# A change to a kernel

A Trainium2 kernel in Tile for eight cores. Each change is traced through the code before it is run; then its result is given, and at the end why.

## The inputs

From the reference program:

~~~python
D_MODEL = 2048
BATCH = 1
SEQ = 256
DEPTH = 1
SB_HEADS = 4
SB_HEAD_DIM = 256
SB_WIDTH = SB_HEADS * SB_HEAD_DIM
Q_BLOCK = 128
K_BLOCK = 128
GM_GROUPS = 4
GM_CHUNK = 128
GM_WIDTH = 512
GM_GROUP_DIM = GM_WIDTH // GM_GROUPS
S5_WIDTH = 512
S5_GROUP_DIM = 16
S5_GROUPS = S5_WIDTH // S5_GROUP_DIM
S5_STATE = 64
S5_DT_MIN = 1e-3
S5_DT_MAX = 1e-1
N_BRANCH = 3
MEM_LEN = 256
X_HEADS = 4
X_HEAD_DIM = 128
X_WIDTH = X_HEADS * X_HEAD_DIM
FFN_HIDDEN = ((8 * D_MODEL + 3 * 256 - 1) // (3 * 256)) * 256
RMS_EPS = 1e-6
OFF_Q = SB_WIDTH
OFF_K = OFF_Q + SB_WIDTH
OFF_V = OFF_K + SB_WIDTH
OFF_GM = OFF_V + 2 * GM_WIDTH
OFF_S5 = OFF_GM + S5_WIDTH
N_IN = OFF_S5 + N_BRANCH * D_MODEL
kernel_name = "hybrid_sb_gmlp_s5_gated_block"
~~~

The reference program's inputs, by name, type and shape, before any split over the cores:

~~~text
x: bfloat16 [1, 256, 2048]
mem: bfloat16 [1, 256, 2048]
mix_pre_gain: bfloat16 [1, 2048]
mix_post_gain: bfloat16 [1, 2048]
w_in: bfloat16 [1, 2048, 10752]
gm_v_gain: bfloat16 [1, 512]
gm_w_s: bfloat16 [1, 4, 128, 128]
gm_b_s: bfloat16 [1, 4, 128]
s5_lam_re: bfloat16 [1, 32, 64]
s5_lam_im: bfloat16 [1, 32, 64]
s5_log_dt: bfloat16 [1, 32]
s5_b_re: bfloat16 [1, 32, 64, 16]
s5_b_im: bfloat16 [1, 32, 64, 16]
s5_c_re: bfloat16 [1, 32, 16, 64]
s5_c_im: bfloat16 [1, 32, 16, 64]
s5_d: bfloat16 [1, 512]
s5_w_glu: bfloat16 [1, 512, 1024]
w_br_a: bfloat16 [1, 1024, 2048]
w_br_b: bfloat16 [1, 512, 2048]
w_br_c: bfloat16 [1, 512, 2048]
w_out: bfloat16 [1, 2048, 2048]
xattn_pre_gain: bfloat16 [1, 2048]
xattn_post_gain: bfloat16 [1, 2048]
mem_gain: bfloat16 [1, 2048]
w_xq: bfloat16 [1, 2048, 512]
w_xkv: bfloat16 [1, 2048, 1024]
w_xo: bfloat16 [1, 512, 2048]
ffn_pre_gain: bfloat16 [1, 2048]
ffn_post_gain: bfloat16 [1, 2048]
w_ffn_in: bfloat16 [1, 2048, 11264]
w_ffn_out: bfloat16 [1, 5632, 2048]
~~~

## The kernel

This version passes the check below. Parts that the changes do not touch are left out, as marked.

~~~python
import ml_dtypes
import numpy as np
from concourse import mybir
import concourse.bass as bass
BF = mybir.dt.bfloat16
F32 = mybir.dt.float32
F16 = mybir.dt.float16
ALU = mybir.AluOpType
ACT = mybir.ActivationFunctionType
G = [list(range(8))]
ALL = ("core_a", "core_b", "hbm")
PAIR = ("core_a", "core_b")
D = 2048
EPS = 1e-6
S2048 = float(np.sqrt(2048.0))
TWO_PI_DN = 6.283185
MAGIC = 12582912.0
SHARED = {
    "t2A": ("tu", "sm0", "th0", "x1f"),
    "t2B": ("tk", "sm1", "th1", "n5t"),
    "t2C": ("fs", "sm2", "th2", "x3"),
    "t2D": ("tu2", "sm3", "mg0", "n1t"),
# ... lines 23 to 25 left out
    "c4": ("xq", "yA", "bcA"),
    "c6": ("w_su", "w_kv", "w_2t"),
    "c7": ("xT", "mT", "foA"),
    "c8": ("xown", "w_2_4"),
    "c9": ("w_gv", "xv"),
# ... lines 31 to 54 left out
    "wT": ("hidt",),
    "az": ("mix",),
    "ll": ("sg",),
}
TAGS = {n: t for t, names in SHARED.items() for n in names}
def input_shard_spec():
    return {
        "gm_v_gain": (None, ALL),
        "gm_w_s": (None, PAIR, None, None),
        "gm_b_s": (None, PAIR, None),
        "s5_lam_re": (None, ALL, None),
        "s5_lam_im": (None, ALL, None),
        "s5_log_dt": (None, ALL),
        "s5_b_re": (None, ALL, None, None),
        "s5_b_im": (None, ALL, None, None),
        "s5_c_re": (None, ALL, None, None),
        "s5_c_im": (None, ALL, None, None),
        "s5_d": (None, ALL),
        "w_br_a": (None, None, ALL),
        "w_br_b": (None, None, ALL),
        "w_br_c": (None, None, ALL),
        "w_out": (None, ALL, None),
        "w_xkv": (None, None, ALL),
        "w_ffn_out": (None, ALL, None),
    }
def _tables():
    p = np.arange(128)
    ident = np.eye(128, dtype=np.float32)
# ... lines 83 to 97 left out
def kernel(tc, ins, outs):
    nc = tc.nc
    V, S, P, T, SY = nc.vector, nc.scalar, nc.gpsimd, nc.tensor, nc.sync
# ... lines 101 to 103 left out
    pid = SY.partition_id()
    pid_v = V.partition_id()
    par_v = pid_v % 2
    head = pid // 2
    w_in = ins["w_in"][0].rearrange("(k p) n -> p k n", p=128)
    w_f1 = ins["w_ffn_in"][0].rearrange("(k p) n -> p k n", p=128)
    ET = mybir.EngineType
# ... lines 111 to 114 left out
    ):
        def tile(shape, dt, name, bufs=None):
            return sb.tile(shape, dt, name=name, tag=TAGS.get(name, name))
        def mmt(name):
            return pp.tile([128, 512], F32, name=name, tag="mm", bufs=6)
        def tpt(name, dt=BF):
            return pp.tile([128, 512 if dt == F32 else 1024], dt, name=name, tag="tp", bufs=2)
        def big(shape, name):
            return sb.tile(shape, BF, name=name, tag="big", bufs=9)
        def halves(dst, src, n):
            h = n // 2
            for i in range(2):
                SY.dma_start(out=dst[:, i * h:(i + 1) * h], in_=src[:, i * h:(i + 1) * h])
        xin = [tile([128, D], BF, f"xin{t}") for t in range(2)]
        for t in range(2):
            for hh in range(2):
# ... lines 131 to 133 left out
        S.dma_start(out=const[:], in_=const_d[:, :])
        graw0 = tile([16, 128], BF, "graw0")
        S.dma_start(out=graw0[:], in_=ins["mix_pre_gain"][0].rearrange("(k p) -> k p", p=128))
# ... lines 137 to 145 left out
        with nc.allow_non_contiguous_dma(reason="small parameter loads"):
# ... lines 147 to 155 left out
        SY.dma_start(out=w_su[:, :, 0:64], in_=w_in[:, :, bass.ds(pid * 64 + 4096, 64)])
        SY.dma_start(out=w_su[:, :, 64:128], in_=w_in[:, :, bass.ds(pid * 64 + 3072, 64)])
        w_k = big([128, 16, 256], "w_k")
        w_q = big([128, 16, 256], "w_q")
        w_v = big([128, 16, 256], "w_v")
        w_gv = tile([128, 16, 64], BF, "w_gv")
        halves(w_k, w_in[:, :, bass.ds(head * 256 + 1024, 256)], 16)
        halves(w_q, w_in[:, :, bass.ds(head * 256, 256)], 16)
        maskt = tile([128, 2, 128], BF, "maskt")
        SY.dma_start(out=maskt[:].rearrange("p a b -> p (a b)"), in_=mask_d[bass.ds(pid * 128, 128), :])
        halves(w_v, w_in[:, :, bass.ds(head * 256 + 2048, 256)], 16)
        SY.dma_start(out=w_gv[:], in_=w_in[:, :, bass.ds(pid * 64 + 3584, 64)])
        w_g = []
        for i in range(3):
            w = big([128, 16, 256], f"w_g{i}")
            halves(w, w_in[:, :, bass.ds(pid * 256 + 4608 + i * D, 256)], 16)
            w_g.append(w)
            if i == 0:
                wgl = tile([64, 8, 128], BF, "wgl")
                wglu_src = ins["s5_w_glu"][0].rearrange("(r p) n -> p r n", p=64)
                SY.dma_start(out=wgl[:, :, 0:64], in_=wglu_src[:, :, bass.ds(pid * 64, 64)])
                SY.dma_start(out=wgl[:, :, 64:128], in_=wglu_src[:, :, bass.ds(pid * 64 + 512, 64)])
        graw = tile([112, 128], BF, "graw")
        gnames = ["mix_pre_gain", "mix_post_gain", "xattn_pre_gain", "xattn_post_gain",
                  "mem_gain", "ffn_pre_gain", "ffn_post_gain"]
        for i, g in enumerate(gnames):
            SY.dma_start(out=graw[i * 16:(i + 1) * 16, :], in_=ins[g][0].rearrange("(k p) -> k p", p=128))
        xown = tile([32, D], BF, "xown")
        SY.dma_start(out=xown[:], in_=ins["x"][0, bass.ds(pid * 32, 32), :])
        w_bra = tile([128, 8, 256], BF, "w_bra")
        SY.dma_start(out=w_bra[:], in_=ins["w_br_a"][0].rearrange("(k p) n -> p k n", p=128))
        mem = [sb.tile([128, D], BF, name=f"mem{t}", tag=f"xin{t}") for t in range(2)]
        for t in range(2):
            SY.dma_start(out=mem[t][:], in_=ins["mem"][0, t * 128:(t + 1) * 128, :])
        w_brbc = tile([128, 8, 256], BF, "w_brbc")
        SY.dma_start(out=w_brbc[0:64], in_=ins["w_br_c"][0].rearrange("(k p) n -> p k n", p=64))
        SY.dma_start(out=w_brbc[64:128], in_=ins["w_br_b"][0].rearrange("(k p) n -> p k n", p=64))
        w_o = big([128, 2, D], "w_o")
        halves(w_o, ins["w_out"][0].rearrange("(k p) n -> p k n", p=128), 2)
        w_kv = tile([128, 16, 128], BF, "w_kv")
        halves(w_kv, ins["w_xkv"][0].rearrange("(k p) n -> p k n", p=128), 16)
        w_xq = [big([128, 8, 512], f"w_xq{i}") for i in range(2)]
        for i in range(2):
            halves(w_xq[i], ins["w_xq"][0, i * 1024:(i + 1) * 1024, :].rearrange("(k p) n -> p k n", p=128), 8)
        w_xo = [big([128, 2, D], f"w_xo{i}") for i in range(2)]
        for i in range(2):
            halves(w_xo[i], ins["w_xo"][0, i * 256:(i + 1) * 256, :].rearrange("(k p) n -> p k n", p=128), 2)
        w_1 = []
        for kk in range(4):
            w = big([128, 4, 1408], f"w_f1_{kk}")
            SY.dma_start(out=w[:, :, 704:768], in_=w_f1[:, kk * 4:kk * 4 + 4, bass.ds(pid * 704 + 5632 + 640, 64)])
            for q in range(2):
                ks, qs = slice(q * 2, q * 2 + 2), slice(kk * 4 + q * 2, kk * 4 + q * 2 + 2)
                SY.dma_start(out=w[:, ks, 0:704], in_=w_f1[:, qs, bass.ds(pid * 704, 704)])
                SY.dma_start(out=w[:, ks, 768:1408], in_=w_f1[:, qs, bass.ds(pid * 704 + 5632, 640)])
            w_1.append(w)
        w_2 = []
        w2src = ins["w_ffn_out"][0]
        for i in range(5):
            w = tile([128, D], BF, f"w_2_{i}")
            SY.dma_start(out=w[:], in_=w2src[i * 128:(i + 1) * 128, :])
            w_2.append(w)
        w_2t = tile([64, D], BF, "w_2t")
        SY.dma_start(out=w_2t[:], in_=w2src[640:704, :])
        epsD = tile([128, 1], F32, "epsD")
        V.memset(epsD[:], D * EPS)
        eps1 = tile([128, 1], F32, "eps1")
        V.memset(eps1[:], EPS)
        dummy = tile([128, 1], F32, "dummy")
        ident_b = const[:, 0:128]
# ... lines 226 to 233 left out
        gT0 = tile([128, 16], F32, "gT0")
# ... lines 235 to 237 left out
        prm = tile([128, 24, 2], F32, "prm")
        def pr(i):
            return prm[:, i, :]
        LR, LI, DT, LDT, MAG, TH, PH, KK, PHR, ARE, AIM, DEN, T0, T1, FRE, FIM, XM, T2 = range(18)
        def norm_T(src, gains, nm):
            ssq = tile([128, 4], F32, f"{nm}ssq")
            for t in range(2):
                for hh in range(2):
                    h_ = slice(hh * 1024, (hh + 1) * 1024)
                    junk = sb.tile([128, 1024], BF, name=f"{nm}junk{t}{hh}", tag=f"junk{int((t, hh) == (1, 1))}")
                    if (t, hh) != (1, 1):
                        S.activation(junk[:], src[t][:, h_], ACT.Square, accum_out=ssq[:, 2 * t + hh:2 * t + hh + 1])
                    else:
                        V.scalar_tensor_tensor(junk[:], src[t][:, h_], 1.0, src[t][:, h_], op0=ALU.mult,
                                               op1=ALU.mult, accum_out=ssq[:, 3:4])
            sv = tile([128, 2], F32, f"{nm}sv")
            sq2 = ssq[:].rearrange("p (t h) -> p t h", h=2)
            V.tensor_tensor(sv[:], sq2[:, :, 0], sq2[:, :, 1], op=ALU.add)
            ln_ = tile([128, 2], F32, f"{nm}ln")
            S.activation(ln_[:], sv[:], ACT.Ln, scale=1.0 / D, bias=eps1[:])
            rstd = tile([128, 2], F32, f"{nm}rstd")
            S.activation(rstd[:], ln_[:], ACT.Exp, scale=-0.5)
            xn = [src[t][:].bitcast(F16) for t in range(2)]
            for t in range(2):
                V.tensor_scalar(xn[t], src[t][:], rstd[:, t:t + 1], None, op0=ALU.mult)
            xT = tile([128, 16, 256], F16, f"{nm}T")
            for hh in range(4):
                ps = tpt(f"{nm}tp", F16)
                for t in range(2):
                    for j in range(4):
                        k = hh * 4 + j
                        T.transpose(ps[:, (j * 2 + t) * 128:(j * 2 + t + 1) * 128],
                                    xn[t][:, k * 128:(k + 1) * 128], ident_h[:])
                if hh % 2 == 0:
                    V.tensor_tensor(xT[:, hh * 4:(hh + 1) * 4, :],
                                    ps[:].rearrange("p (a b) -> p a b", a=4),
                                    gains[:, hh * 4:(hh + 1) * 4].unsqueeze(2).to_broadcast([128, 4, 256]),
                                    op=ALU.mult)
                else:
                    for j in range(4):
                        k = hh * 4 + j
                        S.activation(xT[:, k, :], ps[:, j * 256:(j + 1) * 256], ACT.Copy, scale=gains[:, k:k + 1])
            return xT
# ... lines 281 to 284 left out
        P.tensor_scalar(pr(KK), pr(PH), MAGIC, MAGIC, op0=ALU.add, op1=ALU.subtract)
        P.tensor_tensor(pr(PHR), pr(PH), pr(KK), op=ALU.subtract)
# ... lines 287 to 299 left out
        with nc.allow_non_contiguous_dma(reason="small parameter loads"):
# ... lines 301 to 308 left out
        xT = norm_T(xin, gT0, "x")
# ... lines 310 to 337 left out
        V.tensor_tensor(pr(DEN), pr(T0), pr(T1), op=ALU.add)
# ... lines 339 to 343 left out
        V.tensor_tensor(pr(T0), pr(T0), pr(T1), op=ALU.add)
        V.tensor_tensor(pr(LR), pr(LR), pr(LI), op=ALU.subtract)
        V.tensor_tensor(pr(FRE), pr(T0), pr(DEN), op=ALU.mult)
        V.tensor_tensor(pr(FIM), pr(LR), pr(DEN), op=ALU.mult)
        bt = tile([128, 4, 2, 16], F32, "bt")
# ... lines 349 to 387 left out
        psz = mmt("psz")
# ... lines 389 to 404 left out
        pd = [tile([128, 2, 256], BF, f"pd{i}") for i in range(4)]
        def pdm(i, a, b, E=V):
            E.tensor_tensor(pd[i][:].rearrange("p a b -> p (a b)"), a[:], b, op=ALU.mult)
        V.tensor_tensor(sm[0][:], psbr[:], Cf, op=ALU.mult)
# ... lines 409 to 415 left out
        mf = maskt[:].rearrange("p a b -> p (a b)")
        az = tile([128, 256], F32, "az")
        S.activation(az[:], psz[:, 0:256], ACT.Abs)
        S.activation(az[:], az[:], ACT.Exp, scale=-1.0)
        ll = tile([128, 256], F32, "ll")
        S.activation(ll[:], az[:], ACT.Ln, bias=1.0)
        zneg = tile([128, 2, 128], F32, "zneg")
        P.tensor_scalar(zneg[:], maskt[:], 1e30, -1e30, op0=ALU.mult, op1=ALU.add)
        sp = tile([128, 256], F32, "sp")
        V.scalar_tensor_tensor(sp[:], psz[:, 0:256], 0.0, ll[:], op0=ALU.max, op1=ALU.add)
        V.tensor_tensor(sp[:], sp[:], mf, op=ALU.mult)
# ... lines 427 to 449 left out
        psv = [None, None]
        def values(t):
            psv[t] = mmt(f"psv{t}")
            for k in range(16):
                T.matmul(psv[t][:, 0:256], xT[:, k, t * 128:(t + 1) * 128], w_v[:, k, :],
                         start=(k == 0), stop=(k == 15))
            for k in range(16):
                T.matmul(psv[t][:, 256:320], xT[:, k, t * 128:(t + 1) * 128], w_gv[:, k, :],
                         start=(k == 0), stop=(k == 15))
# ... lines 459 to 496 left out
        oa = tile([128, 256], F16, "oa")
# ... lines 498 to 502 left out
        psgt = [None] * 3
        th = [None] * 3
        def gate(i, mt):
            if mt == 0:
                psgt[i] = mmt(f"psgt{i}")
                th[i] = tile([128, 512], F32, f"th{i}")
            o_ = slice(mt * 256, (mt + 1) * 256)
            for k in range(16):
                T.matmul(psgt[i][:, o_], w_g[i][:, k, mt * 128:(mt + 1) * 128], xT[:, k, :],
                         start=(k == 0), stop=(k == 15))
        def gate_act(i, mt):
            o_ = slice(mt * 256, (mt + 1) * 256)
            S.activation(th[i][:, o_], psgt[i][:, o_], ACT.Tanh, scale=0.5)
        gate(0, 0)
        gate_act(0, 0)
        gate(0, 1)
        gate_act(0, 1)
        gtot = tile([128, 2], F32, "gtot")
        gx = tile([128, 2], F32, "gx")
        gi_ = tile([128, 2], mybir.dt.int32, "gi_")
        ga = tile([128, 2], F32, "ga")
        V.tensor_reduce(gtot[:], gssA[:].rearrange("p r t -> p t r"), axis=mybir.AxisListType.X, op=ALU.add)
        V.tensor_scalar(gx[:], gtot[:], 1.0 / 512, EPS, op0=ALU.mult, op1=ALU.add)
        V.tensor_scalar(gi_[:], gx[:].bitcast(mybir.dt.int32), 1, None, op0=ALU.arith_shift_right)
        V.tensor_scalar(gi_[:], gi_[:], -1, 0x5F3759DF, op0=ALU.mult, op1=ALU.add)
        y_ = gi_[:].bitcast(F32)
        for it in range(3):
            V.tensor_tensor(ga[:], y_, y_, op=ALU.mult)
            V.scalar_tensor_tensor(ga[:], ga[:], -0.5, gx[:], op0=ALU.mult, op1=ALU.mult)
            V.scalar_tensor_tensor(gtot[:], ga[:], 1.5, y_, op0=ALU.add, op1=ALU.mult)
            y_ = gtot[:]
# ... lines 534 to 536 left out
        gate_act(1, 0)
# ... lines 538 to 548 left out
        sg = tile([128, 256], F32, "sg")
# ... lines 550 to 552 left out
        bcA = tile([128, 8, 256], F16, "bcA")
        with tc.collective(replica_groups=G, shared_outs=[bcA[:]], sems=1, stream="s5") as cc:
            inc = cc.remote_dma_broadcast_einops(bcA[:], bc_out[:], remote_sem=cc.sems[0], repeat="R p f -> S p R f")
            cc.wait_inc(cc.sems[0], inc, acquire=[bcA[:]])
        gate(1, 1)
        gate_act(1, 1)
        gate(2, 0)
        gate_act(2, 0)
        gate(2, 1)
        gate_act(2, 1)
        gps = tpt("gps")
        T.transpose(gps[:, 0:112], graw[:], ident_b[0:112, 0:112])
        gT = tile([128, 7, 16], F32, "gT")
        S.activation(gT[:].rearrange("p a b -> p (a b)"), gps[:, 0:112], ACT.Copy)
        gS = tile([128, 7, 16], F32, "gS")
        S.activation(gS[:].rearrange("p a b -> p (a b)"), gps[:, 0:112], ACT.Copy, scale=S2048)
# ... lines 569 to 573 left out
        psA, psB, psC = mmt("psA"), mmt("psB"), mmt("psC")
        oAv = oA[:].rearrange("p (h q) (d t) -> p h q d t", q=2, d=2)
        mg = [tile([128, 512], F32, f"mg{i}") for i in range(3)]
        mgT = tile([128, 2, 256], F16, "mgT")
        def branch_a(mt):
            ms, o_ = slice(mt * 128, (mt + 1) * 128), slice(mt * 256, (mt + 1) * 256)
            for kt in range(8):
                T.matmul(psA[:, o_], w_bra[:, kt, ms], oAv[:, kt // 2, :, kt % 2, :], start=(kt == 0), stop=(kt == 7))
            V.scalar_tensor_tensor(mg[0][:, o_], th[0][:, o_], 1.0, psA[:, o_], op0=ALU.add, op1=ALU.mult)
        def branch_bc(mt):
            ms, o_ = slice(mt * 128, (mt + 1) * 128), slice(mt * 256, (mt + 1) * 256)
            for r in range(8):
                T.matmul(psB[:, o_], w_brbc[64:128, r, ms], bcA[64:128, r, :], start=(r == 0), stop=(r == 7))
                T.matmul(psC[:, o_], w_brbc[0:64, r, ms], bcA[0:64, r, :], start=(r == 0), stop=(r == 7))
            V.scalar_tensor_tensor(mg[1][:, o_], th[1][:, o_], 1.0, psB[:, o_], op0=ALU.add, op1=ALU.mult)
            V.scalar_tensor_tensor(mg[2][:, o_], th[2][:, o_], 1.0, psC[:, o_], op0=ALU.add, op1=ALU.mult)
            P.tensor_tensor(mg[0][:, o_], mg[0][:, o_], mg[1][:, o_], op=ALU.add)
            V.tensor_tensor(mgT[:, mt, :], mg[0][:, o_], mg[2][:, o_], op=ALU.add)
# ... lines 592 to 595 left out
        S.activation(dummy[:], epsD[:], ACT.Ln)
        def rs(nm, mm, kts, scale, stream, dt, ident):
            sizes = [4, 4, 4, 2, 2]
            rcv = [sb.tile([128, 8, n * 32], dt, name=f"{nm}rcv{i}", tag=f"rcv{i}" if i < 4 else TAGS[f"{nm}rcv4"]) for i, n in enumerate(sizes)]
            c0 = 0
            with tc.collective(replica_groups=G, shared_outs=[r[:] for r in rcv], sems=5, stream=stream) as cc:
                for pc, n in enumerate(sizes):
                    sname = f"snd{pc}" if pc < 3 else f"{nm}snd{pc}"
                    snd = sb.tile([128, 8, n, 32], dt, name=f"{nm}snd{pc}", tag=TAGS[sname])
                    if pc == 0:
                        banks = [mmt(f"{nm}ps") for _ in range(4)]
                        for kt in range(kts):
                            for i in range(4):
                                mm(banks[i][:, 0:256], i, kt, kt == 0, kt == kts - 1)
                        parts = [(b[:, 0:256], 1) for b in banks]
                    else:
                        parts = []
                        for j in range(n // 2):
                            ps = mmt(f"{nm}ps")
                            for i in range(2):
                                for kt in range(kts):
                                    mm(ps[:, i * 256:(i + 1) * 256], c0 + j * 2 + i, kt, kt == 0, kt == kts - 1)
                            parts.append((ps[:], 2))
                    o = 0
                    for j, (ps, w) in enumerate(parts):
                        src = ps.rearrange("p (c s t) -> p s c t", c=w, s=8)
                        dst = snd[:, :, o:o + w, :]
                        o += w
                        if (j + (pc == 4)) % 2 == 0:
                            V.tensor_scalar(dst, src, scale, None, op0=ALU.mult)
                        else:
                            S.activation(dst, src, ACT.Copy, scale=scale)
                    inc = cc.remote_dma_broadcast_einops(
                        rcv[pc][:], snd[:].rearrange("p s c t -> p s (c t)"), remote_sem=cc.sems[pc],
                        rearrange="R p S f -> S p R f")
                    cc.wait_inc(cc.sems[pc], inc, acquire=[rcv[pc][:]])
                    c0 += n
            return rcv, sizes
        def rs_sum(nm, rcv, sizes, ident):
            acc = mmt(f"{nm}acc")
            c0 = 0
            for pc, n in enumerate(sizes):
                for r in range(8):
                    T.matmul(acc[:, c0 * 32:(c0 + n) * 32], ident, rcv[pc][:, r, :], start=(r == 0), stop=(r == 7))
                c0 += n
            return acc
        HV = [(V, slice(0, 256), slice(0, 8)), (V, slice(256, 512), slice(8, 16))]
        def sumsq(src, nm):
            sq = sb.tile([128, 16, 32], BF, name=f"{nm}sq", tag="cc_")
            ps = mmt(f"{nm}ss")
            for _, o_, c_ in HV:
                S.activation(sq[:, c_, :].rearrange("p a b -> p (a b)"), src[:, o_], ACT.Square)
            for k in range(16):
                T.matmul(ps[:, 0:32], ones_b[:], sq[:, k, :], start=(k == 0), stop=(k == 15))
            l_ = sb.tile([128, 32], F32, name=f"{nm}l", tag="nl")
            S.activation(l_[:], ps[:, 0:32], ACT.Ln, bias=epsD[:])
            r = sb.tile([128, 32], F32, name=f"{nm}r", tag="nr")
            S.activation(r[:], l_[:], ACT.Exp, scale=-0.5)
            return r
        def gb(gi, c_):
            return gS[:, gi, c_].unsqueeze(2).to_broadcast([128, 8, 32])
        def v3(ap):
            return ap.rearrange("p (a b) -> p a b", b=32)
        def post(acc, gi, res, nm, x_):
            t_ = tile([128, 512], F32, f"{nm}t")
            r = sumsq(acc, nm)
            for _, o_, c_ in HV:
                V.tensor_tensor(v3(t_[:, o_]), v3(acc[:, o_]), gb(gi, c_), op=ALU.mult)
            rb = r[:].unsqueeze(1).to_broadcast([128, 8, 32])
            for E, o_, c_ in HV:
                E.tensor_tensor(v3(t_[:, o_]), v3(t_[:, o_]), rb, op=ALU.mult)
                E.tensor_tensor(x_[:, o_], t_[:, o_], res[:, o_], op=ALU.add)
        def mm_out(ps, c, kt, start, stop):
            T.matmul(ps, w_o[:, kt, c * 128:(c + 1) * 128], mgT[:, kt, :], start=start, stop=stop)
        rcv, sizes = rs("e2", mm_out, 2, 0.5, "rs", F16, ident_h[:])
        mT = norm_T(mem, gT[:, 4, :], "m")
        pskv = mmt("pskv")
        for k in range(16):
            T.matmul(pskv[:, 0:256], w_kv[:, k, :], mT[:, k, :], start=(k == 0), stop=(k == 15))
# ... lines 675 to 680 left out
        acc1 = rs_sum("e2", rcv, sizes, ident_h[:])
# ... lines 682 to 685 left out
        for _, o_, c_ in HV:
# ... lines 687 to 696 left out
        for h in range(4):
# ... lines 698 to 710 left out
        xv = tile([128, 2, 4, 128], F16, "xv")
# ... lines 712 to 719 left out
        V.reciprocal(xsum[:], xsum[:])
# ... lines 721 to 757 left out
        S.activation(dummy[:], epsD[:], ACT.Silu)
        def h3k(k):
            return h3A[k // 4][:].rearrange("p r (c t) -> p r c t", c=4)[:, :, k % 4, :]
        hid = tile([128, 5, 256], BF, "hid")
        hidt = tile([64, 256], BF, "hidt")
        rfl = r4A[:].rearrange("p r t -> p (r t)")
        for mi, m in enumerate([0, 5, 1, 2, 3, 4]):
            ps = mmt("psf")
            gu = sb.tile([128, 512], F32, name=f"gu{m}", tag=f"t2{'DF'[mi % 2]}")
            sl = sb.tile([128, 256], F32, name=f"sl{m}", tag=["zm", "sp"][mi % 2])
            if m < 5:
                for half in range(2):
                    for k in range(16):
                        T.matmul(ps[:, half * 256:(half + 1) * 256],
                                 w_1[k // 4][:, k % 4, half * 768 + m * 128:half * 768 + m * 128 + 128], h3k(k),
                                 start=(k == 0), stop=(k == 15))
                    V.tensor_tensor(gu[:, half * 256:(half + 1) * 256], ps[:, half * 256:(half + 1) * 256], rfl, op=ALU.mult)
# ... lines 775 to 777 left out
            else:
                for k in range(16):
# ... lines 780 to 783 left out
                V.tensor_tensor(hidt[:], sl[0:64, :], gu[0:64, 256:512], op=ALU.mult)
        def mm_f2(ps, c, kt, start, stop):
            cs = slice(c * 128, (c + 1) * 128)
            if kt == 1:
                T.matmul(ps, w_2t[:, cs], hidt[:], start=start, stop=stop)
            else:
                m = kt if kt == 0 else kt - 1
                T.matmul(ps, w_2[m][:, cs], hid[:, m, :], start=start, stop=stop)
        S.activation(dummy[:], epsD[:], ACT.Ln)
# ... lines 793 to 796 left out
        foA2 = tile([128, 2, 8, 256], BF, "foA")
        foA = [foA2[:, i] for i in range(2)]
        ov = outs[0][0].rearrange("(r t) (i j f) -> i j t r f", t=32, i=2, j=4)
        with tc.collective(replica_groups=G, shared_outs=[foA2[:]], sems=2, stream="fin") as cc:
            for i in range(2):
# ... lines 802 to 808 left out
                inc = cc.remote_dma_broadcast_einops(foA[i], fo[:], remote_sem=cc.sems[i], repeat="R p f -> S p R f")
                cc.wait_inc(cc.sems[i], inc, acquire=[foA[i]])
        for i in range(2):
            for j in range(4):
                (SY if j % 2 == 0 else S).dma_start(out=ov[i, j], in_=foA[i][32 * j:32 * j + 32, :, :])
~~~

## The check

Each version is built for the chip and then run in the instruction-level simulator with its race detector on. The run must end, and the outputs must be finite and agree with the reference within bounds. A version can fail by a data race, a semaphore race, a deadlock, NaN or inf, wrong values, a read of memory that it has not written, or a refusal by the build. The simulator fills memory that was never written with NaN and refuses most reads of bytes that still belong to an earlier tile. Tile gives a tile its slot at its first write; tiles of one tag take their slots in the order in which the code first writes them, while other ready work may be reordered; a deadlock over slots is found when the kernel is built. The race detector takes semaphore waits and drains, with what follows from them, as order. Queue order serves between TensorE's matmuls and transposes, except in the row-tile case below; on another engine it does not order a compute instruction's write after an earlier compute instruction's read, whatever the distance. It also counts as data races, when nothing orders them, two engines on one PSUM bank and 32-partition quadrant, reads included; two matmuls from different row tiles of one tiling mode into one bank and quadrant; and two Pool instructions in which different Q7 cores both read or both write the same 16 partitions, the cores being counted from each operand's start partition. A wait on an engine's compute instruction covers its earlier compute instructions. Most reads of SBUF or PSUM bytes last written under another tensor's name are refused, padding included.

## Change 1, to the kernel above

~~~diff
--- before.py
+++ after.py
@@ -15,6 +15,7 @@
 S2048 = float(np.sqrt(2048.0))
 TWO_PI_DN = 6.283185
 MAGIC = 12582912.0
+DEPTH = 4
 SHARED = {
     "t2A": ("tu", "sm0", "th0", "x1f"),
     "t2B": ("tk", "sm1", "th1", "n5t"),
@@ -25,9 +26,11 @@
     "t2G": ("xr", "x2"),
     "c4": ("xq", "yA", "bcA"),
     "c6": ("w_su", "w_kv", "w_2t"),
-    "c7": ("xT", "mT", "foA"),
-    "c8": ("xown", "w_2_4"),
-    "c9": ("w_gv", "xv"),
+    "c7": ("mT2",),
+    "xT": ("foA",),
+    "bt": ("oa",),
+    "c8": ("xown", "mT0", "w_2_4"),
+    "c9": ("w_gv", "mT1", "xv"),
     "c10": ("oA", "hid"),
     "xin0": ("w_2_0",),
     "xin1": ("w_2_1",),
@@ -54,7 +57,7 @@
     "yT": ("kvo",),
     "wT": ("hidt",),
     "az": ("mix",),
-    "ll": ("sg",),
+    "az2": ("sg",),
 }
 TAGS = {n: t for t, names in SHARED.items() for n in names}
 def input_shard_spec():
@@ -121,10 +124,18 @@
             return pp.tile([128, 512 if dt == F32 else 1024], dt, name=name, tag="tp", bufs=2)
         def big(shape, name):
             return sb.tile(shape, BF, name=name, tag="big", bufs=9)
-        def halves(dst, src, n):
-            h = n // 2
-            for i in range(2):
-                SY.dma_start(out=dst[:, i * h:(i + 1) * h], in_=src[:, i * h:(i + 1) * h])
+        loads = []
+        def ld(out, in_, depth=0):
+            ins_ = SY.dma_start(out=out, in_=in_)
+            if depth and len(loads) >= depth:
+                tc.add_manual_dep(ins_.ins, loads[-depth].ins.name,
+                                  mybir.DependencyInfo(mybir.DependencyClass.Sync, mybir.DependencyReason.DATA),
+                                  reason="paced load")
+            loads.append(ins_)
+        def pieces(dst, src, n, parts, depth=0):
+            h = n // parts
+            for i in range(parts):
+                ld(dst[:, i * h:(i + 1) * h], src[:, i * h:(i + 1) * h], depth)
         xin = [tile([128, D], BF, f"xin{t}") for t in range(2)]
         for t in range(2):
             for hh in range(2):
@@ -159,69 +170,73 @@
         w_q = big([128, 16, 256], "w_q")
         w_v = big([128, 16, 256], "w_v")
         w_gv = tile([128, 16, 64], BF, "w_gv")
-        halves(w_k, w_in[:, :, bass.ds(head * 256 + 1024, 256)], 16)
-        halves(w_q, w_in[:, :, bass.ds(head * 256, 256)], 16)
+        pieces(w_k, w_in[:, :, bass.ds(head * 256 + 1024, 256)], 16, 2)
+        pieces(w_q, w_in[:, :, bass.ds(head * 256, 256)], 16, 2)
         maskt = tile([128, 2, 128], BF, "maskt")
         SY.dma_start(out=maskt[:].rearrange("p a b -> p (a b)"), in_=mask_d[bass.ds(pid * 128, 128), :])
-        halves(w_v, w_in[:, :, bass.ds(head * 256 + 2048, 256)], 16)
-        SY.dma_start(out=w_gv[:], in_=w_in[:, :, bass.ds(pid * 64 + 3584, 64)])
+        pieces(w_v, w_in[:, :, bass.ds(head * 256 + 2048, 256)], 16, 4, DEPTH)
+        ld(w_gv[:], w_in[:, :, bass.ds(pid * 64 + 3584, 64)], DEPTH)
         w_g = []
         for i in range(3):
             w = big([128, 16, 256], f"w_g{i}")
-            halves(w, w_in[:, :, bass.ds(pid * 256 + 4608 + i * D, 256)], 16)
+            pieces(w, w_in[:, :, bass.ds(pid * 256 + 4608 + i * D, 256)], 16, 4, DEPTH)
             w_g.append(w)
             if i == 0:
                 wgl = tile([64, 8, 128], BF, "wgl")
                 wglu_src = ins["s5_w_glu"][0].rearrange("(r p) n -> p r n", p=64)
-                SY.dma_start(out=wgl[:, :, 0:64], in_=wglu_src[:, :, bass.ds(pid * 64, 64)])
-                SY.dma_start(out=wgl[:, :, 64:128], in_=wglu_src[:, :, bass.ds(pid * 64 + 512, 64)])
+                ld(wgl[:, :, 0:64], wglu_src[:, :, bass.ds(pid * 64, 64)], DEPTH)
+                ld(wgl[:, :, 64:128], wglu_src[:, :, bass.ds(pid * 64 + 512, 64)], DEPTH)
         graw = tile([112, 128], BF, "graw")
         gnames = ["mix_pre_gain", "mix_post_gain", "xattn_pre_gain", "xattn_post_gain",
                   "mem_gain", "ffn_pre_gain", "ffn_post_gain"]
         for i, g in enumerate(gnames):
             SY.dma_start(out=graw[i * 16:(i + 1) * 16, :], in_=ins[g][0].rearrange("(k p) -> k p", p=128))
         xown = tile([32, D], BF, "xown")
-        SY.dma_start(out=xown[:], in_=ins["x"][0, bass.ds(pid * 32, 32), :])
+        ld(xown[:], ins["x"][0, bass.ds(pid * 32, 32), :], DEPTH)
         w_bra = tile([128, 8, 256], BF, "w_bra")
-        SY.dma_start(out=w_bra[:], in_=ins["w_br_a"][0].rearrange("(k p) n -> p k n", p=128))
+        pieces(w_bra, ins["w_br_a"][0].rearrange("(k p) n -> p k n", p=128), 8, 2, DEPTH)
         mem = [sb.tile([128, D], BF, name=f"mem{t}", tag=f"xin{t}") for t in range(2)]
         for t in range(2):
-            SY.dma_start(out=mem[t][:], in_=ins["mem"][0, t * 128:(t + 1) * 128, :])
+            pieces(mem[t], ins["mem"][0, t * 128:(t + 1) * 128, :], D, 2, DEPTH)
         w_brbc = tile([128, 8, 256], BF, "w_brbc")
-        SY.dma_start(out=w_brbc[0:64], in_=ins["w_br_c"][0].rearrange("(k p) n -> p k n", p=64))
-        SY.dma_start(out=w_brbc[64:128], in_=ins["w_br_b"][0].rearrange("(k p) n -> p k n", p=64))
+        ld(w_brbc[0:64], ins["w_br_c"][0].rearrange("(k p) n -> p k n", p=64), DEPTH)
+        ld(w_brbc[64:128], ins["w_br_b"][0].rearrange("(k p) n -> p k n", p=64), DEPTH)
         w_o = big([128, 2, D], "w_o")
-        halves(w_o, ins["w_out"][0].rearrange("(k p) n -> p k n", p=128), 2)
+        wo_src = ins["w_out"][0].rearrange("(k p) n -> p k n", p=128)
+        for i in range(2):
+            for j in range(2):
+                ld(w_o[:, i, j * 1024:(j + 1) * 1024], wo_src[:, i, j * 1024:(j + 1) * 1024], DEPTH)
         w_kv = tile([128, 16, 128], BF, "w_kv")
-        halves(w_kv, ins["w_xkv"][0].rearrange("(k p) n -> p k n", p=128), 16)
+        pieces(w_kv, ins["w_xkv"][0].rearrange("(k p) n -> p k n", p=128), 16, 4, DEPTH)
         w_xq = [big([128, 8, 512], f"w_xq{i}") for i in range(2)]
         for i in range(2):
-            halves(w_xq[i], ins["w_xq"][0, i * 1024:(i + 1) * 1024, :].rearrange("(k p) n -> p k n", p=128), 8)
+            pieces(w_xq[i], ins["w_xq"][0, i * 1024:(i + 1) * 1024, :].rearrange("(k p) n -> p k n", p=128), 8, 4, DEPTH)
         w_xo = [big([128, 2, D], f"w_xo{i}") for i in range(2)]
         for i in range(2):
-            halves(w_xo[i], ins["w_xo"][0, i * 256:(i + 1) * 256, :].rearrange("(k p) n -> p k n", p=128), 2)
+            for k in range(2):
+                pieces(w_xo[i][:, k], ins["w_xo"][0, i * 256 + k * 128:i * 256 + (k + 1) * 128, :], D, 2, DEPTH)
         w_1 = []
         for kk in range(4):
             w = big([128, 4, 1408], f"w_f1_{kk}")
-            SY.dma_start(out=w[:, :, 704:768], in_=w_f1[:, kk * 4:kk * 4 + 4, bass.ds(pid * 704 + 5632 + 640, 64)])
-            for q in range(2):
-                ks, qs = slice(q * 2, q * 2 + 2), slice(kk * 4 + q * 2, kk * 4 + q * 2 + 2)
-                SY.dma_start(out=w[:, ks, 0:704], in_=w_f1[:, qs, bass.ds(pid * 704, 704)])
-                SY.dma_start(out=w[:, ks, 768:1408], in_=w_f1[:, qs, bass.ds(pid * 704 + 5632, 640)])
+            ld(w[:, :, 704:768], w_f1[:, kk * 4:kk * 4 + 4, bass.ds(pid * 704 + 5632 + 640, 64)], DEPTH)
+            for q in range(4):
+                ld(w[:, q, 0:704], w_f1[:, kk * 4 + q, bass.ds(pid * 704, 704)], DEPTH)
+                ld(w[:, q, 768:1408], w_f1[:, kk * 4 + q, bass.ds(pid * 704 + 5632, 640)], DEPTH)
             w_1.append(w)
         w_2 = []
         w2src = ins["w_ffn_out"][0]
         for i in range(5):
             w = tile([128, D], BF, f"w_2_{i}")
-            SY.dma_start(out=w[:], in_=w2src[i * 128:(i + 1) * 128, :])
+            pieces(w, w2src[i * 128:(i + 1) * 128, :], D, 2, DEPTH)
             w_2.append(w)
-        w_2t = tile([64, D], BF, "w_2t")
-        SY.dma_start(out=w_2t[:], in_=w2src[640:704, :])
+        w_2t = tile([128, D], BF, "w_2t")
+        ld(w_2t[0:64, :], w2src[640:704, :], DEPTH)
         epsD = tile([128, 1], F32, "epsD")
         V.memset(epsD[:], D * EPS)
         eps1 = tile([128, 1], F32, "eps1")
         V.memset(eps1[:], EPS)
         dummy = tile([128, 1], F32, "dummy")
+        S.activation(dummy[:], epsD[:], ACT.Sqrt)
         ident_b = const[:, 0:128]
         trilT = const[:, 256:384]
         tpos = const[:, 384:640]
@@ -235,32 +250,52 @@
         gps0 = tpt("gps0")
         T.transpose(gps0[:, 0:16], graw0[:], ident_b[0:16, 0:16])
         V.tensor_copy(gT0[:], gps0[:, 0:16])
+        def rsqrt2(dst, src, scale, eps):
+            gx = sb.tile([128, 2], F32, name="gx", tag="gx")
+            gi_ = sb.tile([128, 2], mybir.dt.int32, name="gi", tag="gi")
+            ga = sb.tile([128, 2], F32, name="ga", tag="ga")
+            V.tensor_scalar(gx[:], src[:], scale, eps, op0=ALU.mult, op1=ALU.add)
+            V.tensor_scalar(gi_[:], gx[:].bitcast(mybir.dt.int32), 1, None, op0=ALU.arith_shift_right)
+            V.tensor_scalar(gi_[:], gi_[:], -1, 0x5F3759DF, op0=ALU.mult, op1=ALU.add)
+            y_ = gi_[:].bitcast(F32)
+            for it in range(3):
+                V.tensor_tensor(ga[:], y_, y_, op=ALU.mult)
+                V.scalar_tensor_tensor(ga[:], ga[:], -0.5, gx[:], op0=ALU.mult, op1=ALU.mult)
+                V.scalar_tensor_tensor(dst[:], ga[:], 1.5, y_, op0=ALU.add, op1=ALU.mult)
+                y_ = dst[:]
         prm = tile([128, 24, 2], F32, "prm")
         def pr(i):
             return prm[:, i, :]
         LR, LI, DT, LDT, MAG, TH, PH, KK, PHR, ARE, AIM, DEN, T0, T1, FRE, FIM, XM, T2 = range(18)
-        def norm_T(src, gains, nm):
+        def norm_T(src, gains, nm, split, newton):
             ssq = tile([128, 4], F32, f"{nm}ssq")
             for t in range(2):
                 for hh in range(2):
                     h_ = slice(hh * 1024, (hh + 1) * 1024)
-                    junk = sb.tile([128, 1024], BF, name=f"{nm}junk{t}{hh}", tag=f"junk{int((t, hh) == (1, 1))}")
-                    if (t, hh) != (1, 1):
+                    junk = sb.tile([128, 1024], BF, name=f"{nm}junk{t}{hh}", tag=f"junk{int((t, hh) in split)}")
+                    if (t, hh) not in split:
                         S.activation(junk[:], src[t][:, h_], ACT.Square, accum_out=ssq[:, 2 * t + hh:2 * t + hh + 1])
                     else:
                         V.scalar_tensor_tensor(junk[:], src[t][:, h_], 1.0, src[t][:, h_], op0=ALU.mult,
-                                               op1=ALU.mult, accum_out=ssq[:, 3:4])
+                                               op1=ALU.mult, accum_out=ssq[:, 2 * t + hh:2 * t + hh + 1])
             sv = tile([128, 2], F32, f"{nm}sv")
             sq2 = ssq[:].rearrange("p (t h) -> p t h", h=2)
             V.tensor_tensor(sv[:], sq2[:, :, 0], sq2[:, :, 1], op=ALU.add)
-            ln_ = tile([128, 2], F32, f"{nm}ln")
-            S.activation(ln_[:], sv[:], ACT.Ln, scale=1.0 / D, bias=eps1[:])
             rstd = tile([128, 2], F32, f"{nm}rstd")
-            S.activation(rstd[:], ln_[:], ACT.Exp, scale=-0.5)
+            if newton:
+                rsqrt2(rstd, sv, 1.0 / D, EPS)
+            else:
+                S.activation(rstd[:], sv[:], ACT.Sqrt, scale=1.0 / D, bias=eps1[:])
+                V.reciprocal(rstd[:], rstd[:])
             xn = [src[t][:].bitcast(F16) for t in range(2)]
             for t in range(2):
                 V.tensor_scalar(xn[t], src[t][:], rstd[:, t:t + 1], None, op0=ALU.mult)
-            xT = tile([128, 16, 256], F16, f"{nm}T")
+            if nm == "x":
+                whole = tile([128, 16, 256], F16, "xT")
+                xT = [whole[:, 4 * i:4 * i + 4, :] for i in range(4)]
+            else:
+                m0, m1, m2 = tile([128, 8, 256], F16, "mT0"), tile([128, 4, 256], F16, "mT1"), tile([128, 4, 256], F16, "mT2")
+                whole, xT = None, [m0[:, 0:4, :], m0[:, 4:8, :], m1[:], m2[:]]
             for hh in range(4):
                 ps = tpt(f"{nm}tp", F16)
                 for t in range(2):
@@ -269,15 +304,16 @@
                         T.transpose(ps[:, (j * 2 + t) * 128:(j * 2 + t + 1) * 128],
                                     xn[t][:, k * 128:(k + 1) * 128], ident_h[:])
                 if hh % 2 == 0:
-                    V.tensor_tensor(xT[:, hh * 4:(hh + 1) * 4, :],
+                    V.tensor_tensor(xT[hh],
                                     ps[:].rearrange("p (a b) -> p a b", a=4),
                                     gains[:, hh * 4:(hh + 1) * 4].unsqueeze(2).to_broadcast([128, 4, 256]),
                                     op=ALU.mult)
                 else:
                     for j in range(4):
                         k = hh * 4 + j
-                        S.activation(xT[:, k, :], ps[:, j * 256:(j + 1) * 256], ACT.Copy, scale=gains[:, k:k + 1])
-            return xT
+                        S.activation(xT[hh][:, j, :], ps[:, j * 256:(j + 1) * 256], ACT.Copy, scale=gains[:, k:k + 1])
+            return xT if whole is None else whole
+        xT = norm_T(xin, gT0, "x", [(0, 1), (1, 1)], False)
         S.activation(pr(DT), ldt[:], ACT.Exp)
         P.tensor_tensor(pr(TH), lami[:], pr(DT), op=ALU.mult)
         P.tensor_tensor(pr(LDT), lamr[:], pr(DT), op=ALU.mult)
@@ -306,7 +342,6 @@
         P.memset(ones_f[:], 1.0)
         uinc = tile([128, 128], F32, "uinc")
         P.tensor_copy(uinc[:], const[:, 128:256])
-        xT = norm_T(xin, gT0, "x")
         xq = tile([128, 16, 128], F16, "xq")
         Sn = tile([128, 2, 256], F32, "Sn")
         Cs = tile([128, 2, 256], F32, "Cs")
@@ -415,15 +450,12 @@
         V.tensor_tensor_scan(wi[:], magf, sm[2][:], 0.0, op0=ALU.mult, op1=ALU.add)
         mf = maskt[:].rearrange("p a b -> p (a b)")
         az = tile([128, 256], F32, "az")
-        S.activation(az[:], psz[:, 0:256], ACT.Abs)
-        S.activation(az[:], az[:], ACT.Exp, scale=-1.0)
-        ll = tile([128, 256], F32, "ll")
-        S.activation(ll[:], az[:], ACT.Ln, bias=1.0)
+        S.activation(az[:], psz[:, 0:256], ACT.Softplus)
         zneg = tile([128, 2, 128], F32, "zneg")
         P.tensor_scalar(zneg[:], maskt[:], 1e30, -1e30, op0=ALU.mult, op1=ALU.add)
         sp = tile([128, 256], F32, "sp")
-        V.scalar_tensor_tensor(sp[:], psz[:, 0:256], 0.0, ll[:], op0=ALU.max, op1=ALU.add)
-        V.tensor_tensor(sp[:], sp[:], mf, op=ALU.mult)
+        V.tensor_tensor(sp[:], az[:], mf, op=ALU.mult)
+        S.activation(dummy[:], epsD[:], ACT.Exp)
         zm = tile([128, 256], F32, "zm")
         V.tensor_tensor(zm[:], psz[:, 0:256], zneg[:].rearrange("p a b -> p (a b)"), op=ALU.add)
         pdm(0, wr, Cf)
@@ -500,41 +532,29 @@
         with tc.collective(replica_groups=G, shared_outs=[oA[:]], sems=1, stream="att") as cc:
             inc = cc.remote_dma_broadcast_einops(oA[:], oa[:], remote_sem=cc.sems[0], repeat="R p f -> S p R f")
             cc.wait_inc(cc.sems[0], inc, acquire=[oA[:]])
-        psgt = [None] * 3
         th = [None] * 3
         def gate(i, mt):
             if mt == 0:
-                psgt[i] = mmt(f"psgt{i}")
                 th[i] = tile([128, 512], F32, f"th{i}")
-            o_ = slice(mt * 256, (mt + 1) * 256)
+            ps = mmt(f"psgt{i}{mt}")
             for k in range(16):
-                T.matmul(psgt[i][:, o_], w_g[i][:, k, mt * 128:(mt + 1) * 128], xT[:, k, :],
+                T.matmul(ps[:, 0:256], w_g[i][:, k, mt * 128:(mt + 1) * 128], xT[:, k, :],
                          start=(k == 0), stop=(k == 15))
-        def gate_act(i, mt):
-            o_ = slice(mt * 256, (mt + 1) * 256)
-            S.activation(th[i][:, o_], psgt[i][:, o_], ACT.Tanh, scale=0.5)
+            S.activation(th[i][:, mt * 256:(mt + 1) * 256], ps[:, 0:256], ACT.Tanh, scale=0.5)
+        gps = tpt("gps")
+        T.transpose(gps[:, 0:112], graw[:], ident_b[0:112, 0:112])
+        gT = tile([128, 7, 16], F32, "gT")
+        S.activation(gT[:].rearrange("p a b -> p (a b)"), gps[:, 0:112], ACT.Copy)
+        gS = tile([128, 7, 16], F32, "gS")
+        S.activation(gS[:].rearrange("p a b -> p (a b)"), gps[:, 0:112], ACT.Copy, scale=S2048)
         gate(0, 0)
-        gate_act(0, 0)
         gate(0, 1)
-        gate_act(0, 1)
         gtot = tile([128, 2], F32, "gtot")
-        gx = tile([128, 2], F32, "gx")
-        gi_ = tile([128, 2], mybir.dt.int32, "gi_")
-        ga = tile([128, 2], F32, "ga")
         V.tensor_reduce(gtot[:], gssA[:].rearrange("p r t -> p t r"), axis=mybir.AxisListType.X, op=ALU.add)
-        V.tensor_scalar(gx[:], gtot[:], 1.0 / 512, EPS, op0=ALU.mult, op1=ALU.add)
-        V.tensor_scalar(gi_[:], gx[:].bitcast(mybir.dt.int32), 1, None, op0=ALU.arith_shift_right)
-        V.tensor_scalar(gi_[:], gi_[:], -1, 0x5F3759DF, op0=ALU.mult, op1=ALU.add)
-        y_ = gi_[:].bitcast(F32)
-        for it in range(3):
-            V.tensor_tensor(ga[:], y_, y_, op=ALU.mult)
-            V.scalar_tensor_tensor(ga[:], ga[:], -0.5, gx[:], op0=ALU.mult, op1=ALU.mult)
-            V.scalar_tensor_tensor(gtot[:], ga[:], 1.5, y_, op0=ALU.add, op1=ALU.mult)
-            y_ = gtot[:]
+        rsqrt2(gtot, gtot, 1.0 / 512, EPS)
         vn = tile([128, 2, 64], F16, "vn")
         V.tensor_tensor(vn[:], vg[:], gtot[:].unsqueeze(2).to_broadcast([128, 2, 64]), op=ALU.mult)
         gate(1, 0)
-        gate_act(1, 0)
         psm = mmt("psm")
         for t in range(2):
             T.matmul(psm[64:128, t * 128:(t + 1) * 128], vn[:, t, :], wsT[:], start=True, stop=True)
@@ -555,45 +575,38 @@
             inc = cc.remote_dma_broadcast_einops(bcA[:], bc_out[:], remote_sem=cc.sems[0], repeat="R p f -> S p R f")
             cc.wait_inc(cc.sems[0], inc, acquire=[bcA[:]])
         gate(1, 1)
-        gate_act(1, 1)
+        mT = norm_T(mem, gT[:, 4, :], "m", [(1, 1)], True)
         gate(2, 0)
-        gate_act(2, 0)
         gate(2, 1)
-        gate_act(2, 1)
-        gps = tpt("gps")
-        T.transpose(gps[:, 0:112], graw[:], ident_b[0:112, 0:112])
-        gT = tile([128, 7, 16], F32, "gT")
-        S.activation(gT[:].rearrange("p a b -> p (a b)"), gps[:, 0:112], ACT.Copy)
-        gS = tile([128, 7, 16], F32, "gS")
-        S.activation(gS[:].rearrange("p a b -> p (a b)"), gps[:, 0:112], ACT.Copy, scale=S2048)
         xops = tpt("xops")
         for k in range(16):
             T.transpose(xops[:, k * 32:(k + 1) * 32], xown[:, k * 128:(k + 1) * 128], ident_b[0:32, 0:32])
         xr = tile([128, 512], F32, "xr")
         S.activation(xr[:], xops[:, 0:512], ACT.Copy)
-        psA, psB, psC = mmt("psA"), mmt("psB"), mmt("psC")
         oAv = oA[:].rearrange("p (h q) (d t) -> p h q d t", q=2, d=2)
         mg = [tile([128, 512], F32, f"mg{i}") for i in range(3)]
         mgT = tile([128, 2, 256], F16, "mgT")
         def branch_a(mt):
             ms, o_ = slice(mt * 128, (mt + 1) * 128), slice(mt * 256, (mt + 1) * 256)
+            psA = mmt("psA")
             for kt in range(8):
-                T.matmul(psA[:, o_], w_bra[:, kt, ms], oAv[:, kt // 2, :, kt % 2, :], start=(kt == 0), stop=(kt == 7))
-            V.scalar_tensor_tensor(mg[0][:, o_], th[0][:, o_], 1.0, psA[:, o_], op0=ALU.add, op1=ALU.mult)
+                T.matmul(psA[:, 0:256], w_bra[:, kt, ms], oAv[:, kt // 2, :, kt % 2, :], start=(kt == 0), stop=(kt == 7))
+            V.scalar_tensor_tensor(mg[0][:, o_], th[0][:, o_], 1.0, psA[:, 0:256], op0=ALU.add, op1=ALU.mult)
         def branch_bc(mt):
             ms, o_ = slice(mt * 128, (mt + 1) * 128), slice(mt * 256, (mt + 1) * 256)
+            psB, psC = mmt("psB"), mmt("psC")
             for r in range(8):
-                T.matmul(psB[:, o_], w_brbc[64:128, r, ms], bcA[64:128, r, :], start=(r == 0), stop=(r == 7))
-                T.matmul(psC[:, o_], w_brbc[0:64, r, ms], bcA[0:64, r, :], start=(r == 0), stop=(r == 7))
-            V.scalar_tensor_tensor(mg[1][:, o_], th[1][:, o_], 1.0, psB[:, o_], op0=ALU.add, op1=ALU.mult)
-            V.scalar_tensor_tensor(mg[2][:, o_], th[2][:, o_], 1.0, psC[:, o_], op0=ALU.add, op1=ALU.mult)
+                T.matmul(psB[:, 0:256], w_brbc[64:128, r, ms], bcA[64:128, r, :], start=(r == 0), stop=(r == 7))
+                T.matmul(psC[:, 0:256], w_brbc[0:64, r, ms], bcA[0:64, r, :], start=(r == 0), stop=(r == 7))
+            V.scalar_tensor_tensor(mg[1][:, o_], th[1][:, o_], 1.0, psB[:, 0:256], op0=ALU.add, op1=ALU.mult)
+            V.scalar_tensor_tensor(mg[2][:, o_], th[2][:, o_], 1.0, psC[:, 0:256], op0=ALU.add, op1=ALU.mult)
             P.tensor_tensor(mg[0][:, o_], mg[0][:, o_], mg[1][:, o_], op=ALU.add)
             V.tensor_tensor(mgT[:, mt, :], mg[0][:, o_], mg[2][:, o_], op=ALU.add)
         branch_a(0)
         branch_a(1)
         branch_bc(0)
         branch_bc(1)
-        S.activation(dummy[:], epsD[:], ACT.Ln)
+        S.activation(dummy[:], epsD[:], ACT.Sqrt)
         def rs(nm, mm, kts, scale, stream, dt, ident):
             sizes = [4, 4, 4, 2, 2]
             rcv = [sb.tile([128, 8, n * 32], dt, name=f"{nm}rcv{i}", tag=f"rcv{i}" if i < 4 else TAGS[f"{nm}rcv4"]) for i, n in enumerate(sizes)]
@@ -647,10 +660,9 @@
                 S.activation(sq[:, c_, :].rearrange("p a b -> p (a b)"), src[:, o_], ACT.Square)
             for k in range(16):
                 T.matmul(ps[:, 0:32], ones_b[:], sq[:, k, :], start=(k == 0), stop=(k == 15))
-            l_ = sb.tile([128, 32], F32, name=f"{nm}l", tag="nl")
-            S.activation(l_[:], ps[:, 0:32], ACT.Ln, bias=epsD[:])
             r = sb.tile([128, 32], F32, name=f"{nm}r", tag="nr")
-            S.activation(r[:], l_[:], ACT.Exp, scale=-0.5)
+            S.activation(r[:], ps[:, 0:32], ACT.Sqrt, bias=epsD[:])
+            V.reciprocal(r[:], r[:])
             return r
         def gb(gi, c_):
             return gS[:, gi, c_].unsqueeze(2).to_broadcast([128, 8, 32])
@@ -668,10 +680,9 @@
         def mm_out(ps, c, kt, start, stop):
             T.matmul(ps, w_o[:, kt, c * 128:(c + 1) * 128], mgT[:, kt, :], start=start, stop=stop)
         rcv, sizes = rs("e2", mm_out, 2, 0.5, "rs", F16, ident_h[:])
-        mT = norm_T(mem, gT[:, 4, :], "m")
         pskv = mmt("pskv")
         for k in range(16):
-            T.matmul(pskv[:, 0:256], w_kv[:, k, :], mT[:, k, :], start=(k == 0), stop=(k == 15))
+            T.matmul(pskv[:, 0:256], w_kv[:, k, :], mT[k // 4][:, k % 4, :], start=(k == 0), stop=(k == 15))
         kvo = tile([128, 256], F16, "kvo")
         V.tensor_copy(kvo[:], pskv[:, 0:256])
         kvA = tile([128, 8, 256], F16, "kvA")
@@ -694,6 +705,7 @@
                 T.transpose(vps[:, (mc * 4 + h) * 128:(mc * 4 + h + 1) * 128],
                             kvA[:, 4 + h, mc * 128:(mc + 1) * 128], ident_h[:])
         r2 = sumsq(x1[:], "n2")
+        S.activation(dummy[:], epsD[:], ACT.Exp)
         for h in range(4):
             for k in range(16):
                 T.matmul(psx[:, h * 64:(h + 1) * 64], w_xq[k // 8][:, k % 8, h * 128:(h + 1) * 128], x1g[:, k, :, :],
@@ -717,6 +729,7 @@
         xp = tile([128, 256], F32, "xp")
         xsum = tile([128, 1], F32, "xsum")
         S.activation(xp[:], psxz[:, 0:256], ACT.Exp, bias=nm_[:], scale=xs, accum_out=xsum[:])
+        S.activation(dummy[:], epsD[:], ACT.Sqrt)
         V.reciprocal(xsum[:], xsum[:])
         xpb = tile([128, 256], F16, "xpb")
         V.tensor_scalar(xpb[:], xp[:], xsum[:], None, op0=ALU.mult)
@@ -759,29 +772,32 @@
         def h3k(k):
             return h3A[k // 4][:].rearrange("p r (c t) -> p r c t", c=4)[:, :, k % 4, :]
         hid = tile([128, 5, 256], BF, "hid")
-        hidt = tile([64, 256], BF, "hidt")
+        hidt = tile([128, 256], BF, "hidt")
+        P.memset(hidt[64:128, :], 0.0)
+        P.memset(w_2t[64:128, :], 0.0)
         rfl = r4A[:].rearrange("p r t -> p (r t)")
         for mi, m in enumerate([0, 5, 1, 2, 3, 4]):
-            ps = mmt("psf")
             gu = sb.tile([128, 512], F32, name=f"gu{m}", tag=f"t2{'DF'[mi % 2]}")
             sl = sb.tile([128, 256], F32, name=f"sl{m}", tag=["zm", "sp"][mi % 2])
             if m < 5:
                 for half in range(2):
+                    ps = mmt("psf")
                     for k in range(16):
-                        T.matmul(ps[:, half * 256:(half + 1) * 256],
+                        T.matmul(ps[:, 0:256],
                                  w_1[k // 4][:, k % 4, half * 768 + m * 128:half * 768 + m * 128 + 128], h3k(k),
                                  start=(k == 0), stop=(k == 15))
-                    V.tensor_tensor(gu[:, half * 256:(half + 1) * 256], ps[:, half * 256:(half + 1) * 256], rfl, op=ALU.mult)
+                    V.tensor_tensor(gu[:, half * 256:(half + 1) * 256], ps[:, 0:256], rfl, op=ALU.mult)
                     if half == 0:
                         S.activation(sl[:], gu[:, 0:256], ACT.Silu)
                 V.tensor_tensor(hid[:, m, :], sl[:], gu[:, 256:512], op=ALU.mult)
             else:
+                ps = mmt("psf")
                 for k in range(16):
                     T.matmul(ps[:, 0:256], w_1[k // 4][:, k % 4, 640:768], h3k(k), start=(k == 0), stop=(k == 15))
                 V.tensor_tensor(gu[:, 0:256], ps[:, 0:256], rfl, op=ALU.mult)
                 S.activation(sl[0:64, :], gu[0:64, 0:256], ACT.Silu)
                 S.activation(gu[0:64, 256:512], gu[64:128, 0:256], ACT.Copy)
-                V.tensor_tensor(hidt[:], sl[0:64, :], gu[0:64, 256:512], op=ALU.mult)
+                V.tensor_tensor(hidt[0:64, :], sl[0:64, :], gu[0:64, 256:512], op=ALU.mult)
         def mm_f2(ps, c, kt, start, stop):
             cs = slice(c * 128, (c + 1) * 128)
             if kt == 1:
@@ -789,7 +805,7 @@
             else:
                 m = kt if kt == 0 else kt - 1
                 T.matmul(ps, w_2[m][:, cs], hid[:, m, :], start=start, stop=stop)
-        S.activation(dummy[:], epsD[:], ACT.Ln)
+        S.activation(dummy[:], epsD[:], ACT.Sqrt)
         rcv, sizes = rs("e4", mm_f2, 6, 1.0, "rs", BF, ident_b)
         acc3 = rs_sum("e4", rcv, sizes, ident_b)
         x3 = tile([128, 512], BF, "x3")
~~~

### Trace

1. Diff in order.
 - `DEPTH = 4`, used by the loads.
 - `SHARED`: `c7` is only `mT2`; `foA` moves to tag `xT`, `oa` to `bt`, `sg` to `az2`; `c8` is `xown`, `mT0`, `w_2_4`; `c9` gains `mT1`.
 - `halves` becomes `ld`/`pieces`, with a Sync edge to the load `depth` places back. Weight loads are cut finer, `w_2t` grows to 128 rows.
 - `rsqrt2` added. `norm_T` gets `split`, `newton`, Sqrt plus reciprocal, and a four-part result.
 - `norm_T(xin)` moves up. Softplus replaces Abs/Exp/Ln; `ll` goes.
 - `gate` takes one `mm` tile per half; `gps`, `gT`, `gS` move before it. `norm_T(mem)` moves from after `rs("e2")` to between `gate(1, 1)` and `gate(2, 0)`, ahead of `xops`.
 - `psA`, `psB`, `psC`, `psf` become per-half tiles; `sumsq` uses Sqrt; dummy activations change; `hidt` is 128 rows with zeroed upper halves.

2. Paced loads. `tc.add_manual_dep(ins_.ins, loads[-depth].ins.name, ...)` runs before `loads.append(ins_)`. `pieces(w_k..)` and `pieces(w_q..)` append 4 entries with depth 0. The first `w_v` piece takes `loads[-4]`, the first `w_k` piece; the second takes the second `w_k` piece. Every edge points to an earlier load, so can the edges alone form a cycle? No: each target precedes its source in code. They do pass a stall on one load to all later ones.

3. Load shapes. `w_v`: h = 4, slices 0:4 to 12:16. `mem[t]` is sliced on its second axis with h = 1024. `w_xo[i][:, k]` is [128, 2048], cut in two. `w_f1`: q = 0..3 covers columns 0:704 and 768:1408 of every row, and 704:768 comes from the whole-piece load. `w_o` covers both i and both column halves. Each byte is written once.

4. Tag sizes. `xT` and `foA` both take 8192 bytes; `mT0` is 8·256·2 = 4096, the size of `w_2_4` and `xown`; `mT1` and `mT2` are 2048, and `w_gv` and `xv` are 2048. `bt` is 4·2·16·4 = 512, `oa` 512. Growth is small and the total cannot be formed from the printed lines.

5. `rsqrt2(gtot, gtot, ...)`: does writing `dst` destroy its source? `gx` is formed from `src` first, and the loop then reads only `gx`, `ga` and `y_`. On trip 0, `y_` is `gi_`; on trips 1 and 2 it is `dst` in place. The values match the old inline block.

6. Softplus: the old value max(z,0)+ln(1+exp(-|z|)) is softplus of z, so `sp = az*mf` agrees. Whether the enum holds that name or the simulator evaluates it is not printed; the Trainium skill's ScalarE page lists some functions and ends the list with an ellipsis. `ident_h`, which the earlier `norm_T(xin)` needs, is bound in a left-out line. Neither is guessed at.

7. Tag `c8`, one slot unless a left-out pool line says otherwise (the named `bufs` are on `big`, `mm` and `tp`). The tuple order ("xown", "mT0", "w_2_4") has no force, since `TAGS` only maps names to tags. What is the order of first writes? `ld(xown[:], ...)` is first. `pieces(w, w2src[i * 128:(i + 1) * 128, :], D, 2, DEPTH)` with i = 4 writes `w_2_4` in the same load section. `V.tensor_tensor(xT[hh], ...)` for nm = "m", hh = 0, writes `mT0` much later, after `gate(1, 1)`. So the order is `xown`, `w_2_4`, `mT0`.

8. When does `w_2_4` leave? Its reader is `mm_f2`: `T.matmul(ps, w_2[m][:, cs], hid[:, m, :], ...)` with kt = 5, m = 4, inside `rs("e4", ...)`. That needs `hid`, made from `h3k`. What does `mT0` feed? `T.matmul(pskv[:, 0:256], w_kv[:, k, :], mT[k // 4][:, k % 4, :], ...)` for k = 0..7, then `kvo`, `kvA`, the cross attention (`vps`, then `xv`), and its residual into the feed-forward block; some joining lines are left out, but the names follow that path. So `mT0` waits for the release of `w_2_4`, which waits for `mm_f2`, which waits for `hid`, which waits for `mT0`. That is a cycle on any schedule that keeps the tag order.

9. Could it be rescued if `w_2_4` came last, as the tuple suggests? Then `mT0` follows `xown`, whose last reader is `T.transpose(xops[:, k * 32:(k + 1) * 32], xown[:, k * 128:(k + 1) * 128], ...)`. The diff puts `mT = norm_T(mem, ...)` ahead of `xops = tpt("xops")`. Tag `tp` has `bufs=2`, and its writes come in the order mtp hh = 0, 1, 2, 3, then `xops`. Trip hh = 0 fills one slot, hh = 1 the other; hh = 2 needs hh = 0 released, which needs the Vector evacuation into `mT0[:, 0:4, :]`, which needs `c8`, which needs `xown` released by the `xops` transposes, which need a `tp` slot after hh = 2 and hh = 3. A second cycle closes, independent of `w_2_4`. In the code before the change, `mT` sat in `c7` and `norm_T(mem)` came after `xops`, so neither loop existed.

10. `c9` by the same test: `w_gv` is last read in `values(t)`, before the gates; `mT1` is written next and released by `pskv`; `xv` is written after that. This order is sound. `c7` has one tenant. `xT` to `foA`: `xT` is last read by `gate(2, 1)`, and `foA` arrives at the end; closed.

11. Smaller places.
 - `mmt` per half: each `psgt`, `psA` or `psf` tile has one writer group and one reader, with 6 slots; releases follow in order.
 - `hidt[64:128]` and `w_2t[64:128]` are zeroed by Pool before `mm_f2` contracts 128 rows, and rows 0:64 come from `V.tensor_tensor(hidt[0:64, :], ...)` and the load, so no NaN enters there.
 - `gT` and `gS` are written before `norm_T(mem)` reads `gT[:, 4, :]`.
 - `V.reciprocal(r[:], r[:])` has an identical in-place operand.

12. Weighing. The slot cycles on `c8` (`w_2_4` ahead of `mT0`, and `xown` against `tp`) hold on every schedule and are met when Tile allocates slots, before anything is simulated. A refusal earlier, over the Softplus name, the binding of `ident_h` or space, rests on unseen facts and ranks below. The expected outcome is a deadlock over slots, found when the kernel is built.

Verdict before the run: it deadlocks (chance of passing: 4 in 100).

### Result

The version deadlocked.

~~~text
concourse.bass_interp.DeadlockException: Deadlock detected!
Tile mtp_881 (needed by I-882, InstMatmult from kernel.py::304) is waiting for a slot of tag 'tp' of pool 'ps' (bufs=2); all of that tag's slots are held by mtp_858, mtp_868.
Tile w_f1_3_251 (needed by I-252, InstDMACopy from kernel.py::129) is waiting for a slot of tag 'big' of pool 'sb' (bufs=9); all of that tag's slots are held by w_f1_0_221, w_f1_1_231, w_f1_2_241, w_g2_164, w_o_191, w_xo0_211, w_xo1_212, w_xq0_201, w_xq1_202.
If the tiles on a line above must be live at the same time, raise bufs= for their tag or give some of them another tag.
Core 0, ins I-253, InstDMACopy from kernel.py::129 deadlocked waiting for instruction I-252, InstDMACopy from kernel.py::129 to start in instruction I-253
Core 0, ins I-254, InstDMACopy from kernel.py::129 deadlocked waiting for instruction I-253, InstDMACopy from kernel.py::129 to start in instruction I-254
Core 0, ins I-259, InstDMACopy from kernel.py::129 deadlocked waiting for instruction I-255, InstDMACopy from kernels/t
~~~

## Trying a fix

Steps 7 to 9 hold: mtp_858 and mtp_868 wait for mT0 in c8, so mtp_881, needed by I-882, gets no tp slot; w_f1_3_251 waits behind w_g2_164. The printed message is cut. Repair needs xops, mT0, pskv, then w_2_4 in code order, without extra space.

~~~diff
--- before.py
+++ after.py
@@ -226,5 +226,5 @@
         w_2 = []
         w2src = ins["w_ffn_out"][0]
-        for i in range(5):
+        for i in range(4):
             w = tile([128, D], BF, f"w_2_{i}")
             pieces(w, w2src[i * 128:(i + 1) * 128, :], D, 2, DEPTH)
@@ -576,7 +576,4 @@
             cc.wait_inc(cc.sems[0], inc, acquire=[bcA[:]])
         gate(1, 1)
-        mT = norm_T(mem, gT[:, 4, :], "m", [(1, 1)], True)
-        gate(2, 0)
-        gate(2, 1)
         xops = tpt("xops")
         for k in range(16):
@@ -584,4 +581,7 @@
         xr = tile([128, 512], F32, "xr")
         S.activation(xr[:], xops[:, 0:512], ACT.Copy)
+        mT = norm_T(mem, gT[:, 4, :], "m", [(1, 1)], True)
+        gate(2, 0)
+        gate(2, 1)
         oAv = oA[:].rearrange("p (h q) (d t) -> p h q d t", q=2, d=2)
         mg = [tile([128, 512], F32, f"mg{i}") for i in range(3)]
@@ -684,4 +684,7 @@
         for k in range(16):
             T.matmul(pskv[:, 0:256], w_kv[:, k, :], mT[k // 4][:, k % 4, :], start=(k == 0), stop=(k == 15))
+        w = tile([128, D], BF, "w_2_4")
+        pieces(w, w2src[512:640, :], D, 2, DEPTH)
+        w_2.append(w)
         kvo = tile([128, 256], F16, "kvo")
         V.tensor_copy(kvo[:], pskv[:, 0:256])
~~~

Tag c8 now passes from xown, read by xops, to mT0, read by pskv, and then to w_2_4. The mtp tiles can drain, gate(2, 1) can free w_g2, and w_f1_3 can load. The late load still precedes mm_f2 and its pacing edges point backward. Tile sizes are unchanged. Remaining risks are Softplus in the simulator, left-out users of shared tags, and a race that the deadlock hid; a pass is likelier than not. Chance of passing: 72 in 100.

The patched version passed the check.

The pass confirms that ordering `c8` as `xown`, `mT0`, `w_2_4`, together with `xops` ahead of `norm_T(mem)`, cures the deadlock for the check; the patched version was not run on a chip. The printed part of the message names no tile of `c8`; that `mtp_858` and `mtp_868` wait for `mT0` there is read from the code. No run tested the `xops` move or the `w_2_4` move alone. "Repair needs xops, mT0, pskv, then w_2_4" asks too much: tag order needs `w_2_4` only after `mT0`, not after `pskv`. The early place of one load is given up.

## Why change 1 failed

The rule is the settled one: tiles of one tag are first written in code order, and a tile gets its slot at that write. Before the change, `mT` was in `c7`, behind only `xT`, and `norm_T(mem, ...)` stood after the `xops` transposes. So no weight load stood ahead of it in its tag, and the `tp` tiles did not have to wait for `xown`.

On a chip. The build stops while the instructions are being ordered, so no program exists and nothing reaches a chip.

The trace in hindsight. Step 7 decided it, and step 9 traced the `tp` jam. Step 2's "all later ones" is false, because at `DEPTH = 4` the edges alone carry a stall only to every fourth later load.

The trace missed printed links. One is `w_f1_3` waiting on `big` while `w_g2` is held. Another is `w_2_0`, ahead of `w_2_4` in the loads: it takes tag `xin0` after `mem[0]`, which the transposes for hh = 2 and hh = 3 still have to read. Step 9's second cycle, offered as a fallback, was already active, because `w_2_4` also needs the slot of `xown`. The patched version passes with `w_2_0` still loaded early, so that link needed no move of its own.

Step 6's doubts over Softplus and `ident_h`, and step 12's over space, are settled: the patched version keeps those lines and passes. Step 8 leaned on left-out lines for the path from `kvA` to `hid`.

To carry over. When a tile joins a shared tag or its first write moves, list that tag's first writes in code order, early weight loads included, and check that each earlier tenant's last reader can run without the later one. Where a transposing helper moves, repeat this for the PSUM tag it shares with that reader.
